# A change to a kernel

A Trainium2 kernel in raw Bass. Each change is traced through the code before it is run; then its result is given, and at the end why.

## The inputs

From the reference program:

~~~python
D_MODEL = 1024
BATCH = 1
SEQ = 512
DEPTH = 1
DEC_BATCH = 1
DEC_SEQ = 32
PAST_LEN = 256
CHUNK = 64
EPS = 1e-6
NEG = -1e30
N_HEADS_A = 16
N_KV_A = 4
GROUP_A = N_HEADS_A // N_KV_A
HEAD_DIM_A = D_MODEL // N_HEADS_A
WINDOW = 128
WIN_CHUNKS = WINDOW // CHUNK
BAND = (WIN_CHUNKS + 1) * CHUNK
N_HEADS_B = 4
DV_B = D_MODEL // N_HEADS_B
DK_B = DV_B // 2
GATE_RANK = 16
GATE_TAU = 16.0
GLA_BLOCK = 16
D_FF = (((8 * D_MODEL + 2) // 3 + 255) // 256) * 256
WA_Q = N_HEADS_A * HEAD_DIM_A
WA_KV = N_KV_A * HEAD_DIM_A
WB_K = N_HEADS_B * DK_B
WB_V = N_HEADS_B * DV_B
SPLIT_SIZES = (WA_Q, WA_KV, WA_KV, WB_K, WB_K, WB_V, WB_V, GATE_RANK, D_MODEL, D_MODEL)
SPLIT_POINTS = tuple(int(v) for v in np.cumsum(SPLIT_SIZES)[:-1])
P_IN = int(sum(SPLIT_SIZES))
kernel_name = "hybrid_swa_sink_gla_stream_step"
_drawn_inputs = setup_inputs
def setup_inputs(seed: int = 0) -> dict:
    key = jax.random.key(seed)
    ks = jax.random.split(key, 20)
    nrm = lambda k, shape, s: jax.random.normal(k, shape, jnp.float32) * s
    L = min(WINDOW, PAST_LEN)
    return {
        "x_prompt": nrm(ks[0], (BATCH, SEQ, D_MODEL), 1.0),
        "x_sample": nrm(ks[1], (DEC_BATCH, DEC_SEQ, D_MODEL), 1.0),
        "cache_swa_k": nrm(ks[2], (DEPTH, DEC_BATCH, L, N_KV_A, HEAD_DIM_A), 1.0),
        "cache_swa_v": nrm(ks[3], (DEPTH, DEC_BATCH, L, N_KV_A, HEAD_DIM_A), 1.0),
        "state_gla": nrm(ks[4], (DEPTH, DEC_BATCH, N_HEADS_B, DK_B, DV_B), 0.5),
        "w_in": nrm(ks[5], (DEPTH, D_MODEL, P_IN), D_MODEL ** -0.5),
        "w_a2": nrm(ks[6], (DEPTH, GATE_RANK, WB_K), GATE_RANK ** -0.5),
        "b_a": nrm(ks[7], (DEPTH, WB_K), 0.1),
        "g_q": 1.0 + nrm(ks[8], (DEPTH, HEAD_DIM_A), 0.02),
        "g_k": 1.0 + nrm(ks[9], (DEPTH, HEAD_DIM_A), 0.02),
        "sinks": nrm(ks[10], (DEPTH, N_HEADS_A), 0.5),
        "g_ob": 1.0 + nrm(ks[11], (DEPTH, DV_B), 0.02),
        "w_out": nrm(ks[12], (DEPTH, D_MODEL, D_MODEL), D_MODEL ** -0.5),
        "g_mix": 1.0 + nrm(ks[13], (DEPTH, D_MODEL), 0.02),
        "g_ffn": 1.0 + nrm(ks[14], (DEPTH, D_MODEL), 0.02),
        "w_gate": nrm(ks[15], (DEPTH, D_MODEL, D_FF), D_MODEL ** -0.5),
        "w_up": nrm(ks[16], (DEPTH, D_MODEL, D_FF), D_MODEL ** -0.5),
        "w_down": nrm(ks[17], (DEPTH, D_FF, D_MODEL), D_FF ** -0.5),
    }
def setup_inputs(seed=0):
    import zlib
    import numpy as np
    out = dict(_drawn_inputs(seed))
    spreads = {}
    factors = {'g_q': 40.533, 'sinks': 200.0, 'g_ob': 8.0, 'g_ffn': 4.048}
    for name, (base, spread) in spreads.items():
        noise = np.random.default_rng([zlib.crc32(name.encode()), seed]).standard_normal(out[name].shape)
        drawn = base * np.exp(spread * noise) if base else spread * noise
        out[name] = __import__('jax').numpy.asarray(drawn.astype(out[name].dtype))
    for name, factor in factors.items():
        out[name] = (out[name] * factor).astype(out[name].dtype)
    return out
~~~

## The kernel

This version passes the check below. Parts that the changes do not touch are left out, as marked.

~~~python
from contextlib import ExitStack
import numpy as np
import concourse.bass as bass
from concourse import mybir
F32 = mybir.dt.float32
F32R = mybir.dt.float32r
I32 = mybir.dt.int32
ALU = mybir.AluOpType
ACT = mybir.ActivationFunctionType
P = 128
D = 1024
SEQ = 512
DEC = 32
T = SEQ + DEC
TH = T // 2
KC = D // P
EPS = 1e-6
NEG = -1e30
HEADS_A, KV_A, HD = 16, 4, 64
CHUNK, WINDOW = 64, 128
HEADS_B, DK, DV = 4, 128, 256
# ... lines 22 to 28 left out
RING = 4
LN_EXP, EXP_TANH = "natural_log_exp_and_others", "exp_and_others"
TOK = [(j * P, P) for j in range(SEQ // P)] + [(SEQ, DEC)]
NJ = len(TOK)
SJ = NJ - 1
ROWS_ACT, ROWS_DVE = (0, 2, 4), (1, 3)
SCALE_ACT, SCALE_DVE = (0, 2), (1, 3, 4)
def input_tiles():
    tiles = [("a1", 0, [(O_A1, P)])]
    for h in range(HEADS_B):
# ... lines 39 to 42 left out
    tiles += [("qA", 4 * u + i, [(O_QA + (8 * u + i) * HD, HD), (O_QA + (8 * u + 4 + i) * HD, HD)])
# ... lines 44 to 53 left out
GU0, DN0 = [], []
_n = OUT0 + KC
for _m in FF_GROUPS:
    GU0.append(_n)
    DN0.append(_n + 2 * _m)
    _n += 2 * _m + KC
N_TILES = _n
N_SMALL = 9
USES = [2 if kind in ("vB", "vA", "kA", "qA") else 1 for kind, _, _ in IN_TILES]
USES += [1] * (N_TILES - N_IN)
POST_TILES = [n for n in range(N_IN) if USES[n] == 2]
def uses_before(n):
# ... lines 66 to 80 stand in the diff
        if n >= 1 and IN_TILES[n - 1][0] in ("kA", "qA"):
            order.append(("post", n - 1))
        order += [("gla", h) for h in range(HEADS_B) if n == gla_tile(h, 3)]
    return order
NORMS = norm_order()
def unit_shape(u):
# ... lines 87 to 90 left out
    return g, j, par, heads, TOK[j][1], lo, hi
def mixer_program(nc, x_prompt, x_sample, cache_k, cache_v, state, w_in, w_a2, b_a, g_q, g_k, sinks,
                  g_ob, w_out, g_mix, g_ffn, w_gate, w_up, w_down,
                  y_prompt, y_sample, nk_p, nv_p, ns_p, nk_s, nv_s, ns_s):
    with ExitStack() as ctx:
        def sem(name):
            return ctx.enter_context(nc.semaphore(name))
        def tensor(where, name, shape, dt=F32):
            return where.enter_context(nc.sbuf_tensor(name, shape, dt))
        h_hi = tensor(ctx, "h_hi", [P, KC, T], F32R)
        h_lo = tensor(ctx, "h_lo", [P, KC, T], F32R)
# ... lines 102 to 106 left out
        param = tensor(ctx, "param", [P, 24])
        eps = tensor(ctx, "eps", [P, 1])
        one = tensor(ctx, "one", [P, 1])
        sinkb = tensor(ctx, "sinkb", [P, HEADS_A])
# ... lines 111 to 113 left out
        rt = tensor(ctx, "rt", [P, T])
        rv = tensor(ctx, "rv", [P, T])
        G_MIX, G_FFN, B_A, G_OB, G_Q, G_K = 0, 8, 16, 20, 22, 23
# ... lines 117 to 127 left out
        prow = tensor(gla, "prow", [24, P])
        srow = tensor(gla, "srow", [1, HEADS_A])
# ... lines 130 to 138 left out
        S = tensor(gla, "S", [P, 3, DV])
# ... lines 140 to 156 left out
        prob = tensor(att_mem, "prob", [P, NB, 2, 2 * P])
# ... lines 158 to 160 left out
        mx = tensor(att_mem, "mx", [P, NB, 2])
        nm = tensor(att_mem, "nm", [P, NB, 2])
        sd = tensor(att_mem, "sd", [P, NB, 2])
        es = tensor(att_mem, "es", [P, NB, 2])
        sm = tensor(att_mem, "sm", [P, NB, 2])
        den = tensor(att_mem, "den", [P, NB, 2])
        rd = tensor(att_mem, "rd", [P, NB, 2])
# ... lines 168 to 172 left out
        xtok = tensor(rows, "xtok", [P, NJ, D])
# ... lines 174 to 181 left out
        ytok = tensor(ffn_work, "ytok", [P, 2, NJ, P])
        ffn_work.close()
        mix.close()
        f_mem = ExitStack()
        f_hi = tensor(f_mem, "f_hi", [P, KC, T], F32R)
        f_lo = tensor(f_mem, "f_lo", [P, KC, T], F32R)
        f_mem.close()
# ... lines 189 to 194 stand in the diff
            return ap.rearrange("p (b n) -> p b n", b=2)
        wload = [sem(f"wload{r}") for r in range(RING)]
        w_split = sem("w_split")
        pool_step = sem("pool_step")
# ... lines 199 to 201 left out
        in_x = [sem(f"in_x{j}") for j in range(NJ)]
        in_small = sem("in_small")
# ... lines 204 to 207 left out
        act_step = sem("act_step")
        dve_step = sem("dve_step")
        setup_pe = sem("setup_pe")
        param_ok = sem("param_ok")
        x_sq = sem("x_sq")
        x_sums = sem("x_sums")
        x_root = sem("x_root")
        x_scaled = sem("x_scaled")
        x_turned = sem("x_turned")
        h_hi_ok = sem("h_hi_ok")
        h_ok = sem("h_ok")
        r_ok = sem("r_ok")
        norm_done = sem("norm_done")
        z_done = sem("z_done")
        z_abs = sem("z_abs")
# ... lines 223 to 236 left out
        gla_norm = sem("gla_norm")
# ... lines 238 to 271 left out
        @block.sync
        def _(sp):
            def load_rows(js):
                for j in js:
# ... lines 276 to 282 stand in the diff
                at = 0
                for col, width in runs:
                    src = w_in[0, :, col:col + width].rearrange("(k p) n -> p k n", p=P)
# ... lines 286 to 293 stand in the diff
                                     (vc[:, :], cache_v[0, 0].rearrange("t h d -> t (h d)")),
                                     (Sin[:, :, :], state[0, 0].rearrange("h k v -> k h v"))]:
                        sp.dma_start(dst, src).then_inc(in_caches, 16)
            def stream(n0, turns, source, kc=KC):
# ... lines 298 to 306 left out
            load_rows(range(NJ))
            stream(OUT0 + RING, KC // RING - 1, lambda i, t: block_of(w_out, 0, KC, (i + 1) * (RING * P) + t * P))
            f0 = 0
            for g, m in enumerate(FF_GROUPS):
                stream(GU0[g], 2 * m // RING, lambda i, t: block_of(
                    (w_gate, w_up)[t % 2], 0, KC, i * (2 * P) + (f0 + t // 2) * P))
                stream(DN0[g], KC // RING, lambda i, t: block_of(
# ... lines 314 to 316 left out
        def _(pool):
# ... lines 318 to 324 left out
            pool.affine_select(out=cmask[:, :], in_=cmask[:, :], compare_op=ALU.is_ge, fill=0.0,
                               base=0, pattern=[[1, P]], channel_multiplier=-1).then_inc(pool_step, 1)
            pool.wait_ge(pool_step, 3)
# ... lines 328 to 333 stand in the diff
            for n in range(RING):
                pool.wait_ge(hi_done, n + 1)
                low_part(n)
            with pool.Fori(1, N_TILES // RING) as i:
# ... lines 338 to 340 left out
            for n in range(N_TILES // RING * RING, N_TILES):
# ... lines 342 to 344 left out
        def _(pe):
            def chunk(slot, ps, kc, last, b_hi, b_lo):
                for b in range(2):
# ... lines 348 to 351 left out
                    mm = pe.matmul(o, w_lo[:, slot, kc, :], b_hi[:, kc, cols], start=False, stop=(kc == last))
                return mm
            pe.wait_ge(const_pool, 1)
            pe.wait_ge(const_dve, 1)
            pe.wait_ge(in_small, 16 * N_SMALL)
            pe.transpose(XB[0][:, 0:24], prow[:, :], ident[0:24, 0:24])
            pe.matmul(XB[1][:, 0:HEADS_A], ones[0:1, :], srow[:, :], start=True, stop=True).then_inc(setup_pe, 1)
# ... lines 359 to 371 stand in the diff
                pe.wait_ge(in_caches, 16 * 4)
                pe.wait_ge(h_ok, KC)
                if h >= 2:
                    pe.wait_ge(z_free, h - 1)
                for b in range(2):
                    mm = pe.matmul(X[h % 2][:, 512 * b:512 * b + TH], wa2[:, h * DK:(h + 1) * DK],
                                   a1T[:, b * TH:(b + 1) * TH], start=True, stop=True)
                mm.then_inc(z_done, 1)
            def second_use(n):
                ps = G[n % 2]
                pe.wait_ge(set_free[n % 2], uses_before(n) + 1)
                if IN_TILES[n][0] in ("vB", "vA"):
                    for j, (t0, nt) in enumerate(TOK):
                        mm = pe.transpose(ps[0:nt, j * P:(j + 1) * P], raw[:, n % 2, t0:t0 + nt], ident[:, :])
                else:
                    for b in range(2):
                        for r in (slice(0, HD), slice(HD, P)):
                            mm = pe.matmul(ps[r, 512 * b:512 * b + TH], ones[r, 0:HD],
                                           sq[r, n % 2, b * TH:(b + 1) * TH], start=True, stop=True)
                mm.then_inc(post_done, 1)
            def gla_scores(h):
                pe.wait_ge(gla_in, h + 1)
                pe.wait_ge(z_free, HEADS_B)
                if h >= 1:
                    pe.wait_ge(gla_norm, h)
                for c in range(NJ - 1):
                    k = slice(c * P, (c + 1) * P)
                    pe.matmul(XB[0][:, k], kL[:, k], qL[:, k], start=True, stop=True)
                    pe.matmul(XB[1][0:64, c * P + 64:(c + 1) * P], x64[:, c * P:c * P + 64],
                              x64[:, c * P + 64:(c + 1) * P], start=True, stop=True)
                    for a in (0, 64):
                        pe.matmul(XB[1][a:a + 32, c * P + a + 32:c * P + a + 64], x32[:, c * P + a:c * P + a + 32],
# ... lines 404 to 407 left out
                pe.transpose(XB[2][0:DEC, P:2 * P], kT[:, h % 2, s], ident[:, :]).then_inc(gla_att, 1)
# ... lines 409 to 419 left out
            def gla_outputs(h):
                pe.wait_ge(gla_state, h + 1)
                for f in range(2):
# ... lines 423 to 430 left out
                    mm = pe.matmul(XB[f][:, 0:DEC], Sin[:, h, v], qT[:, h % 2, SEQ:T], start=False, stop=True)
                mm.then_inc(gla_out, 1)
            def gla_squares(h):
                pe.wait_ge(gla_sq, h + 1)
                for b in range(2):
                    for f in range(2):
                        mm = pe.matmul(X[0][:, 512 * b:512 * b + TH], ones[:, :],
                                       sq[:, f, b * TH:(b + 1) * TH], start=(f == 0), stop=(f == 1))
                mm.then_inc(gla_ssq, 1)
            def keys_out():
                pe.wait_ge(norm_done, NORMS.index(("post", TILE_OF["kA", 1])) + 1)
                pe.wait_ge(gla_norm, HEADS_B)
                for u in range(2):
                    pe.transpose(XB[0][:, u * P:(u + 1) * P], kAT[:, u, SEQ - P:SEQ], ident[:, :])
                    pe.transpose(XB[1][0:DEC, u * P:(u + 1) * P], kAT[:, u, SEQ:T], ident[:, :])
                    mm = pe.transpose(XB[2][:, u * P:(u + 1) * P], kc_tok[:, u * P:(u + 1) * P], ident[:, :])
                mm.then_inc(kt_done, 1)
            def unit_scores(u):
# ... lines 449 to 455 left out
                t0 = TOK[j][0]
                for a, head in enumerate(heads):
                    q = qAT[hf, 4 * (g // 2) + head % 4, t0:t0 + nq]
                    o = XB[u % 2][0:nq, a * 2 * P:(a + 1) * 2 * P]
                    if j == SJ:
                        pe.matmul(o[:, 0:P], q, kcT[hf, g // 2, :], start=True, stop=True)
                        mm = pe.matmul(o[:, P:P + DEC], q, kAT[hf, g // 2, SEQ:T], start=True, stop=True)
                    else:
                        mm = pe.matmul(o[:, lo:hi], q, kAT[hf, g // 2, t0 - P + lo:t0 - P + hi],
                                       start=True, stop=True)
                mm.then_inc(qk_done, 1)
            def unit_turn(u):
# ... lines 468 to 471 left out
                for a in range(2):
                    for kt in range(lo // P, 2):
                        nk = min(hi - kt * P, P)
                        c0 = (2 * a + kt) * P
                        mm = pe.transpose(XB[2][0:nk, c0:c0 + nq], prob[0:nq, u % NB, a, kt * P:kt * P + nk],
                                          ident[0:nq, 0:nq])
                mm.then_inc(pt_done, 1)
            def unit_values(u):
# ... lines 480 to 483 left out
                o = XB[3][par * HD:(par + 1) * HD, 0:2 * P].rearrange("p (a n) -> p a n", a=2)[:, :, 0:nq]
                for kt in range(lo // P, 2):
                    nk = min(hi - kt * P, P)
                    if j == SJ:
                        v = vc[:, g * HD:(g + 1) * HD] if kt == 0 else vA[0:nk, SJ, g * HD:(g + 1) * HD]
                    else:
                        v = vA[:, j - 1 + kt, g * HD:(g + 1) * HD]
                    mm = pe.matmul(o, v, probT[0:nk, u % 2, :, kt, 0:nq], start=(kt == lo // P), stop=(kt == 1))
                mm.then_inc(pv_done, 1)
# ... lines 493 to 500 stand in the diff
                put(n + 1, 3, second_use, n)
# ... lines 502 to 509 stand in the diff
                if u < NU:
                    put(n, k, unit_scores, u)
                if LAG_T <= u < NU + LAG_T:
                    put(n, k, unit_turn, u - LAG_T)
                if u >= LAG_V:
                    put(n, k, unit_values, u - LAG_V)
            for n in range(N_IN):
# ... lines 517 to 519 left out
                for kc in range(KC):
                    if n == 0:
                        pe.wait_ge(h_ok, kc + 1)
                    mm = chunk(n % RING, G[n % 2], kc, KC - 1, h_hi, h_lo)
                    if kc == KC - 1:
                        mm.then_inc(gemm_done, 1)
                    for step, args in beside.get((n, kc), ()):
                        step(*args)
            def turn_residual(i):
                if i == 0:
                    for j in range(NJ):
# ... lines 531 to 534 left out
                for j, (t0, nt) in enumerate(TOK):
                    mm = pe.transpose(X[0][:, t0:t0 + nt], xtok[0:nt, j, i * P:(i + 1) * P], ident[0:nt, 0:nt])
                mm.then_inc(xt_done, 1)
            for i in range(KC):
# ... lines 539 to 541 left out
                for kc in range(KC):
                    if i == 0:
                        pe.wait_ge(m_lo_ok, kc + 1)
                    mm = chunk(n % RING, G[n % 2], kc, KC - 1, h_hi, h_lo)
                    if kc == KC - 1:
                        mm.then_inc(gemm_done, 1)
# ... lines 548 to 551 left out
            def turn_rows(i):
# ... lines 553 to 556 left out
                for j, (t0, nt) in enumerate(TOK):
                    mm = pe.transpose(X[i % 2][0:nt, j * P:(j + 1) * P], x2T[:, i, t0:t0 + nt], ident[:, :])
                mm.then_inc(yt_done, 1)
            for n in range(GU0[0], GU0[0] + RING):
                pe.wait_ge(w_split, n + 1)
                pe.wait_ge(set_free[n % 2], uses_before(n))
                for kc in range(KC):
                    if n == GU0[0]:
                        pe.wait_ge(f_ok, kc + 1)
                    mm = chunk(n % RING, G[n % 2], kc, KC - 1, f_hi, f_lo)
                    if kc == KC - 1:
                        mm.then_inc(gemm_done, 1)
                    if n == GU0[0] and kc == KC - 1:
                        pe.wait_ge(x2_sum, KC)
                        for b in range(2):
                            mm = pe.matmul(X[1][:, 512 * b:512 * b + TH], ones[:, :],
                                           rv[:, b * TH:(b + 1) * TH], start=True, stop=True)
                        mm.then_inc(x2_ssq, 1)
            for g, m in enumerate(FF_GROUPS):
                with pe.Fori(1 if g == 0 else 0, 2 * m // RING) as i:
                    for t in range(RING):
# ... lines 578 to 580 left out
                        for kc in range(KC):
                            mm = chunk(n % RING, G[n % 2], kc, KC - 1, f_hi, f_lo)
                        mm.then_inc(gemm_done, 1)
                before = sum(FF_GROUPS[:g])
                if g < len(FF_GROUPS) - 1:
                    with pe.Fori(0, KC // RING) as i:
                        for t in range(RING):
# ... lines 588 to 590 left out
                            for kc in range(m):
                                if t == 0:
                                    pe.wait_ge(mid_ok, before + kc + 1)
                                mm = chunk(n % RING, G[n % 2], kc, m - 1, h_hi, h_lo)
                            mm.then_inc(gemm_done, 1)
                else:
                    for i in range(KC):
                        n = DN0[g] + i
                        pe.wait_ge(w_split, n + 1)
                        pe.wait_ge(set_free[n % 2], uses_before(n))
                        for kc in range(m):
                            if i == 0:
                                pe.wait_ge(mid_ok, before + kc + 1)
                            mm = chunk(n % RING, G[n % 2], kc, m - 1, h_hi, h_lo)
                        mm.then_inc(gemm_done, 1)
# ... lines 606 to 609 left out
        def _(act):
            steps = [0]
            def link(ins):
                steps[0] += 1
                ins.then_inc(act_step, 1)
                act.wait_ge(act_step, steps[0])
            def high_part(n, turn=None):
                slot = n % RING
                if turn is None:
                    act.wait_ge(wload[slot], 32 * (n // RING + 1))
                    if n >= RING:
                        act.wait_ge(gemm_done, n - RING + 1)
                else:
# ... lines 623 to 640 stand in the diff
                nt = TOK[j][1]
                act.wait_ge(in_x[j], 16)
                if k >= 2:
# ... lines 644 to 667 stand in the diff
                    act.wait_ge(z_ln, h)
                act.activation(h2(tB[:, 0:T]), halves(X[h % 2]), ACT.Abs,
                               bias=param[:, B_A + h:B_A + h + 1]).then_inc(z_abs, 1)
                act.wait_ge(z_abs, h + 1)
                link(act.activation(tB[:, 0:T], tB[:, 0:T], ACT.Exp, scale=-1.0))
# ... lines 673 to 675 left out
            def gla_exps(h, part):
                if part == 1:
                    act.wait_ge(d_ok, 5 * h + 4)
                    act.activation(tB[:, 0:T], tA[:, 0:T], ACT.Exp, scale=1.0 / TAU).then_inc(e_ok, 1)
                    act.wait_ge(d_ok, 5 * h + 5)
                    act.activation(tC[:, :].rearrange("p (c n) -> p c n", n=P), CB[:, h, :, 1:P + 1],
                                   ACT.Exp, scale=1.0 / TAU).then_inc(e_ok, 1)
# ... lines 683 to 685 left out
                act.wait_ge(cum_ok, HEADS_B)
                act.activation(dec[:, h % 2, :], CB[:, h, :, P], ACT.Exp, scale=1.0 / TAU).then_inc(e_ok, 1)
                act.wait_ge(d_ok, 5 * h + 1)
                act.activation(tB[:, 0:T], tA[:, 0:T], ACT.Exp, scale=1.0 / TAU).then_inc(e_ok, 1)
                act.activation(tC[:, 0:T], tA[:, 0:T], ACT.Exp, scale=-1.0 / TAU).then_inc(e_ok, 1)
                act.wait_ge(d_ok, 5 * h + 2)
                act.activation(tB[:, 0:SEQ], tA[:, 0:SEQ], ACT.Exp, scale=1.0 / TAU).then_inc(e_ok, 1)
                act.wait_ge(d_ok, 5 * h + 3)
                act.activation(tC[:, 0:SEQ], tA[:, 0:SEQ], ACT.Exp, scale=1.0 / TAU).then_inc(e_ok, 1)
            def gla_copy_keys(h):
                act.wait_ge(gla_att, h + 1)
                link(act.activation(kot[:, 0:4, :], XB[3].rearrange("p (c n) -> p c n", c=4), ACT.Copy))
                act.activation(kot[0:DEC, SJ, :], XB[2][0:DEC, P:2 * P], ACT.Copy).then_inc(gla_kot, 1)
# ... lines 699 to 707 left out
            def root():
                link(act.activation(rs[:, :], rv[:, :], ACT.Ln))
                act.activation(rt[:, :], rs[:, :], ACT.Exp, scale=-0.5).then_inc(r_ok, 1)
# ... lines 711 to 716 left out
            def read_out(n):
# ... lines 718 to 721 left out
                if kind == "a1":
                    act.activation(h2(a1T[:, :]), ps[0:RANK], ACT.Copy).then_inc(set_free[s], 1)
                elif kind in ("kB", "qB"):
                    if i >= 2:
                        act.wait_ge(gla_out, i - 1)
                    dst = (kT if kind == "kB" else qT)[:, i % 2, :]
                    act.activation(h2(dst), ps, ACT.Copy,
                                   scale=1.0 if kind == "kB" else float(DK) ** -0.5).then_inc(set_free[s], 1)
                elif kind in ("vB", "vA"):
                    free_raw(n)
                    act.activation(h2(raw[:, s, :]), ps, ACT.Copy).then_inc(set_free[s], 1)
                elif kind in ("kA", "qA"):
                    free_raw(n)
                    act.wait_ge(gla_ssq, sum(gla_tile(h, 2) < n for h in range(HEADS_B)))
                    link(act.activation(h2(sq[:, s, :]), ps, ACT.Square))
                    act.activation(h2(raw[:, s, :]), ps, ACT.Copy).then_inc(set_free[s], 1)
                elif kind == "ga":
                    if i == 0:
                        act.wait_ge(gla_norm, HEADS_B)
                        for r in range(2):
                            act.wait_ge(s_out[r], 32 * HEADS_B // 2)
                    act.activation(h2(gaT[:, i, :]), ps, ACT.Tanh, scale=0.5).then_inc(set_free[s], 1)
                elif kind == "rb":
                    if i >= 1:
                        act.wait_ge(set_free[s], uses_before(n))
                    act.activation(h2(th[:, 0, :]), ps, ACT.Tanh, scale=0.5).then_inc(tanh_ok, 1)
                elif kind == "gb":
                    if i >= 1:
                        act.wait_ge(gb_used, i)
                    act.activation(h2(th[:, 1, :]), ps, ACT.Tanh, scale=0.5).then_inc(set_free[s], 1)
            def keys_out():
# ... lines 753 to 755 left out
                act.activation(kout[0:DEC, 1, :], XB[1][0:DEC, 0:2 * P], ACT.Copy).then_inc(kt_out, 1)
# ... lines 757 to 776 left out
            def unit_copy(u):
# ... lines 778 to 781 left out
                src = XB[2].rearrange("p (a k n) -> p a k n", a=2, k=2)
                if j < SJ and lo == 0:
                    act.activation(probT[:, u % 2, :, :, :], src, ACT.Copy).then_inc(pt_copied, 1)
                    return
                for kt in range(lo // P, 2):
                    nk = min(hi - kt * P, P)
                    ins = act.activation(probT[0:nk, u % 2, :, kt, 0:nq], src[0:nk, :, kt, 0:nq], ACT.Copy)
                ins.then_inc(pt_copied, 1)
            def slot(u):
                if 0 <= u < NU:
                    unit_exp(u)
                if LAG_T <= u < NU + LAG_T:
                    unit_copy(u - LAG_T)
            def merged_high_part(i):
                act.wait_ge(m_ok, i + 1)
                act.activation(h_hi[:, i, :], obT[:, i, :], ACT.Copy).then_inc(m_hi_ok, 1)
            for n in range(N_IN):
                if 1 <= n <= HEADS_B:
                    gate_logs(n - 1)
                if n >= 1 and IN_TILES[n - 1][0] in ("kA", "qA"):
                    act.wait_ge(set_free[(n - 1) % 2], uses_before(n - 1) + 2)
                    root()
# ... lines 804 to 812 stand in the diff
                if n == N_IN - 1:
                    act.wait_ge(gemm_done, N_IN)
# ... lines 815 to 820 stand in the diff
                for h in range(HEADS_B):
                    if n == gla_tile(h, 2):
                        states_out(h)
                        gla_copy_out(h)
                for h in range(HEADS_B):
                    for part in range(2):
                        if n == GLA_INPUTS[h] + part:
                            gla_exps(h, part)
                if n == KEYS_OUT:
                    keys_out()
            for i in range(EARLY, KC):
                merged_high_part(i)
            high_part(N_IN - 1 + RING)
            act.wait_ge(out_sem, 64)
            for i in range(KC):
# ... lines 836 to 839 left out
                act.activation(xTi[:, i % 2, :], X[0][:, 0:T], ACT.Copy).then_inc(xt_ok, 1)
# ... lines 841 to 844 left out
                act.activation(f_hi[:, i, :], x2g[:, i % 2, :], ACT.Copy).then_inc(f_hi_ok, 1)
                high_part(n + RING)
            act.preload_act_table_set(LN_EXP)
            act.wait_ge(norm_done, len(NORMS) + 1)
            root()
            act.preload_act_table_set(EXP_TANH)
            before = 0
            for g, m in enumerate(FF_GROUPS):
                with act.Fori(0, m // 2) as i:
                    for r in range(2):
                        n = GU0[g] + 2 * r
                        act.wait_ge(set_free[n % 2], i * 2 + (uses_before(n) + 1))
                        act.activation(ft[:, r, :], fg[:, r, :], ACT.Tanh, scale=0.5).then_inc(silu_ok, 1)
                        high_part(n + RING, i)
                        act.wait_ge(set_free[(n + 1) % 2], i * 2 + (uses_before(n + 1) + 1))
                        act.activation(h_hi[:, bass.ds(i * 2 + r, 1), :], fa[:, r:r + 1, :], ACT.Copy)\
                            .then_inc(mid_hi_ok, 1)
                        high_part(n + 1 + RING, i)
                before += m
                if g < len(FF_GROUPS) - 1:
# ... lines 865 to 874 stand in the diff
                link(act.activation(ytok[:, i % 2, 0:4, :], X[i % 2][:, 0:SEQ].rearrange("p (j n) -> p j n", n=P),
                                    ACT.Copy))
                act.activation(ytok[0:DEC, i % 2, SJ, :], X[i % 2][0:DEC, SEQ:SEQ + P], ACT.Copy).then_inc(y_ok, 1)
                act.wait_ge(y_ok, i + 1)
                c = slice(i * P, (i + 1) * P)
# ... lines 880 to 885 stand in the diff
        def _(dve):
            steps = [0]
            def link(ins):
                steps[0] += 1
                ins.then_inc(dve_step, 1)
                dve.wait_ge(dve_step, steps[0])
            def refine(x, r, t, done=None):
                link(dve.scalar_tensor_tensor(out=t, in0=x, scalar=-0.5, in1=r, op0=ALU.mult, op1=ALU.mult))
                link(dve.tensor_tensor(t, t, r, ALU.mult))
                ins = dve.scalar_tensor_tensor(out=r, in0=t, scalar=1.5, in1=r, op0=ALU.add, op1=ALU.mult)
# ... lines 896 to 900 left out
            dve.memset(rv[:, 0:NJ], 1.0).then_inc(const_dve, 1)
            link(dve.memset(one[:, :], 1.0))
            dve.memset(eps[:, :], EPS).then_inc(const_dve, 1)
# ... lines 904 to 931 stand in the diff
            dve.wait_ge(const_pool, 2)
            link(dve.tensor_scalar(rs[:, 0:2 * P], dist[:, :], -1.0, None, ALU.mult))
            link(dve.tensor_tensor(dist[:, :], dist[:, :], rs[:, 0:2 * P], ALU.max))
            def gate_sums(h):
# ... lines 936 to 938 left out
                dve.tensor_scalar(h2(tA[:, 0:T]), halves(X[h % 2]), param[:, B_A + h:B_A + h + 1], 0.0,
# ... lines 940 to 945 left out
                dve.tensor_tensor_scan(CB[:, h, :, :].rearrange("p c n -> p (c n)"),
                                       reset[:, :, :].rearrange("p c n -> p (c n)"),
                                       lab[:, :, :].rearrange("p c n -> p (c n)"), 0.0,
                                       ALU.mult, ALU.add).then_inc(cum_ok, 1)
            def gla_inputs(h, part):
# ... lines 951 to 973 left out
                if part == 0:
# ... lines 975 to 979 left out
                    dve.wait_ge(cum_ok, HEADS_B)
# ... lines 981 to 999 left out
                dve.tensor_tensor(x2, halves_of(P, q[:, 0:SEQ])[1], e2, ALU.mult).then_inc(d_ok, 1)
# ... lines 1001 to 1004 left out
                dve.tensor_tensor(q, q, tC[:, 0:T], ALU.mult).then_inc(gla_in, 1)
            def gla_mask(h):
# ... lines 1007 to 1014 left out
                dve.tensor_tensor(att[0:DEC, SJ, 0:DEC], XB[2][0:DEC, 0:DEC], cmask[0:DEC, 0:DEC],
                                  ALU.mult).then_inc(gla_masked, 1)
            def gla_states(h):
# ... lines 1018 to 1022 left out
                for c in range(1, 4):
                    dst = S[:, c, :] if c < 3 else Sfin[:, h % 2, :]
                    link(dve.scalar_tensor_tensor(out=dst, in0=S[:, c - 1, :], scalar=dec[:, h % 2, c:c + 1],
                                                  in1=add(c), op0=ALU.mult, op1=ALU.add))
                dve.scalar_tensor_tensor(out=Ssmp[:, h % 2, :], in0=Sin[:, h, :], scalar=dec[:, h % 2, SJ:SJ + 1],
                                         in1=XB[3][:, 0:DV], op0=ALU.mult, op1=ALU.add).then_inc(gla_state, 1)
            def mean_square(ps, scale, read):
                dve.tensor_scalar(h2(rv[:, :]), halves(ps), scale, EPS, ALU.mult, ALU.add).then_inc(*read)
            def gla_norms(h):
# ... lines 1032 to 1034 left out
                dve.wait_ge(gla_norm, h + 1)
# ... lines 1036 to 1042 left out
            def second_use(n):
# ... lines 1044 to 1046 left out
                if kind in ("vB", "vA"):
                    dst = vB[:, (i // 2) % 2] if kind == "vB" else vA
                    f = slice((i % 2) * P, (i % 2) * P + P)
                    link(dve.tensor_copy(dst[:, 0:4, f], ps[:, 0:SEQ].rearrange("p (j n) -> p j n", n=P)))
                    dve.tensor_copy(dst[0:DEC, SJ, f], ps[0:DEC, SEQ:SEQ + P]).then_inc(set_free[s], 1)
                else:
# ... lines 1053 to 1056 left out
                    dst, g = (kAT, G_K) if kind == "kA" else (qAT, G_Q)
                    dve.scalar_tensor_tensor(out=dst[:, i, :], in0=raw[:, s, :], scalar=param[:, g:g + 1],
                                             in1=rt[:, :], op0=ALU.mult, op1=ALU.mult).then_inc(norm_done, 1)
            def biases(pair):
                if pair == 0:
                    for r in range(2):
                        dve.wait_ge(s_out[r], 32 * HEADS_B // 2)
                    dve.wait_ge(gla_ssq, HEADS_B)
# ... lines 1065 to 1071 left out
            def unit_max(u):
# ... lines 1073 to 1075 left out
                if u >= NB:
                    dve.wait_ge(pt_done, u - NB + 1)
# ... lines 1078 to 1096 left out
            def unit_out(u):
# ... lines 1098 to 1104 left out
                src = XB[3][r, 0:2 * P].rearrange("p (a n) -> p a n", a=2)[:, :, 0:nq]
# ... lines 1106 to 1114 left out
            def gates(n):
# ... lines 1116 to 1123 left out
                elif kind == "gb":
                    dve.wait_ge(set_free[s], uses_before(n) + 1)
                    dve.scalar_tensor_tensor(out=rbu[:, :], in0=th[:, 1, :], scalar=1.0, in1=rbu[:, :],
                                             op0=ALU.add, op1=ALU.mult).then_inc(gb_used, 1)
                    dve.wait_ge(gb_used, i + 1)
                    link(dve.tensor_tensor(obT[:, i, :], obT[:, i, :], rbu[:, :], ALU.mult))
            def merge(i):
                dve.wait_ge(oa_ok, 2 * NJ * (i // 2 + 1))
# ... lines 1132 to 1183 left out
            for i in range(KC):
# ... lines 1185 to 1192 left out
                dve.tensor_scalar(x2g[:, i % 2, :], x2T[:, i, :], param[:, G_FFN + i:G_FFN + i + 1], None,
                                  ALU.mult).then_inc(f_in, 1)
# ... lines 1195 to 1207 left out
            for g, m in enumerate(FF_GROUPS):
# ... lines 1209 to 1235 left out
                with dve.Fori(0, KC // RING) as i:
                    for t in range(RING):
# ... lines 1238 to 1240 left out
                        dve.tensor_tensor(x, halves(G[n % 2]), x, ALU.add).then_inc(set_free[n % 2], 1)
# ... lines 1242 to 1260 left out
~~~

## The check

Each version is built for the chip and then run in the instruction-level simulator with its race detector on. The run must end, and the outputs must be finite and agree with the reference within bounds. A version can fail by a data race, a semaphore race, a deadlock, NaN or inf, wrong values, a read of memory that it has not written, or a refusal by the build. The simulator fills memory that was never written with NaN and refuses most reads of bytes that still belong to an earlier tile.

## Change 1, to the kernel above

~~~diff
--- before.py
+++ after.py
@@ -66,15 +66,15 @@
     return sum(USES[m] for m in range(n % 2, n, 2))
 UNITS = [(g, j, par) for g in range(KV_A) for j in range(NJ) for par in range(2)]
 NU = len(UNITS)
-NB = 3
-LAG_T, LAG_V = 2, 3
+NB = 4
+LAG_T, LAG_V = 3, 4
 UNIT0 = TILE_OF["ga", 1]
-EARLY = 2
+EARLY = 4
 KEYS_OUT = TILE_OF["qA", 2]
 BIAS0 = TILE_OF["qA", 1]
 def gla_tile(h, step):
     return 7 + 4 * h + (0, 1, 1, 2)[step]
-GLA_INPUTS = [max(3 + 4 * h, HEADS_B) for h in range(HEADS_B)]
+GLA_INPUTS = [max(3 + 4 * h, HEADS_B + 1) for h in range(HEADS_B)]
 def norm_order():
     order = []
     for n in range(N_IN + 1):
@@ -189,6 +189,7 @@
         G = [ctx.enter_context(nc.psum_tensor(f"G{s}", [P, 2 * 512], F32)) for s in range(2)]
         X = [ctx.enter_context(nc.psum_tensor(f"X{s}", [P, 2 * 512], F32)) for s in range(2)]
         XB = [X[b // 2][:, 512 * (b % 2):512 * (b % 2) + 512] for b in range(4)]
+        TURNED = [X[0], X[1], G[1]]
         def halves(ps):
             return ps[:, :].rearrange("p (b n) -> p b n", b=2)[:, :, 0:TH]
         def h2(ap):
@@ -276,7 +277,7 @@
                     t0, nt = TOK[j]
                     src = x_sample[0] if j == SJ else x_prompt[0, t0:t0 + nt, :]
                     sp.dma_start(xtok[0:nt, j, :], src).then_inc(in_x[j], 16)
-            load_rows([0])
+            load_rows(range(NJ))
             for n, (_kind, _i, runs) in enumerate(IN_TILES):
                 if n >= RING:
                     sp.wait_ge(w_split, n - RING + 1)
@@ -286,8 +287,6 @@
                     sp.dma_start(wraw[:, n % RING, :, at:at + width], src).then_inc(
                         wload[n % RING], 32 // len(runs))
                     at += width
-                if n == 0:
-                    load_rows(range(1, NJ))
                 if n == RING - 1:
                     for dst, src in [(wa2[:, :], w_a2[0]),
                                      (kc_tok[:, :], cache_k[0, 0].rearrange("t h d -> t (h d)")),
@@ -328,6 +327,15 @@
             cm = cmask[:, :].rearrange("p (b n) -> p b n", b=4)
             pool.affine_select(out=cm, in_=cm, compare_op=ALU.is_ge, fill=0.0, base=0,
                                pattern=[[-32, 4], [0, 32]], channel_multiplier=1).then_inc(const_pool, 1)
+            for dst, src in [
+                    (prow[G_MIX:G_MIX + 8, :], g_mix[0].rearrange("(r n) -> r n", n=P)),
+                    (prow[G_FFN:G_FFN + 8, :], g_ffn[0].rearrange("(r n) -> r n", n=P)),
+                    (prow[B_A:B_A + 4, :], b_a[0].rearrange("(r n) -> r n", n=P)),
+                    (prow[G_OB:G_OB + 2, :], g_ob[0].rearrange("(r n) -> r n", n=P)),
+                    (prow[G_Q:G_Q + 1, 0:HD], g_q), (prow[G_Q:G_Q + 1, HD:P], g_q),
+                    (prow[G_K:G_K + 1, 0:HD], g_k), (prow[G_K:G_K + 1, HD:P], g_k),
+                    (srow[:, :], sinks)]:
+                pool.dma_start(dst, src).then_inc(in_small, 16)
             def low_part(slot):
                 pool.tensor_tensor(w_lo[:, slot, :, :], wraw[:, slot, :, :],
                                    w_hi[:, slot, :, :].bitcast(F32), ALU.subtract).then_inc(w_split, 1)
@@ -359,13 +367,15 @@
             pe.wait_ge(param_ok, 1)
             pe.wait_ge(x_scaled, NJ)
             def turn_input(c):
-                if c >= 2:
-                    pe.wait_ge(h_ok, c - 1)
+                if c == KC // 2:
+                    pe.wait_ge(x_scaled, 2 * NJ)
+                if c >= 3:
+                    pe.wait_ge(h_ok, c - 2)
                 for j, (t0, nt) in enumerate(TOK):
-                    mm = pe.transpose(X[c % 2][:, t0:t0 + nt], xtok[0:nt, j, c * P:(c + 1) * P],
+                    mm = pe.transpose(TURNED[c % 3][:, t0:t0 + nt], xtok[0:nt, j, c * P:(c + 1) * P],
                                       ident[0:nt, 0:nt])
                 mm.then_inc(x_turned, 1)
-            for c in range(2):
+            for c in range(3):
                 turn_input(c)
             def gate_logits(h):
                 pe.wait_ge(set_free[0], 1)
@@ -493,8 +503,8 @@
             beside = {}
             def put(n, k, step, *args):
                 beside.setdefault((n, k), []).append((step, args))
-            for c in range(2, KC):
-                put(0, c - 2, turn_input, c)
+            for c in range(3, KC):
+                put(0, c - 3, turn_input, c)
             for h in range(HEADS_B):
                 put(1 + h, 3, gate_logits, h)
             for n in POST_TILES:
@@ -502,8 +512,8 @@
             for h in range(HEADS_B):
                 put(gla_tile(h, 0), 3, gla_scores, h)
                 put(gla_tile(h, 1), 1, gla_updates, h)
-                put(gla_tile(h, 2), 7, gla_outputs, h)
-                put(gla_tile(h, 3), 5, gla_squares, h)
+                put(gla_tile(h, 2) + 1, 1, gla_outputs, h)
+                put(gla_tile(h, 3), 7, gla_squares, h)
             put(KEYS_OUT, 7, keys_out)
             for u in range(NU + LAG_V):
                 n, k = UNIT0 + u // 2, 3 + 4 * (u % 2)
@@ -623,18 +633,6 @@
                     act.wait_ge(wload[slot], turn * 32 + 32 * (n // RING + 1))
                     act.wait_ge(gemm_done, turn * RING + (n - RING + 1))
                 act.activation(w_hi[:, slot, :, :], wraw[:, slot, :, :], ACT.Copy).then_inc(hi_done, 1)
-            small_loads = [
-                (prow[G_MIX:G_MIX + 8, :], g_mix[0].rearrange("(r n) -> r n", n=P)),
-                (prow[G_FFN:G_FFN + 8, :], g_ffn[0].rearrange("(r n) -> r n", n=P)),
-                (prow[B_A:B_A + 4, :], b_a[0].rearrange("(r n) -> r n", n=P)),
-                (prow[G_OB:G_OB + 2, :], g_ob[0].rearrange("(r n) -> r n", n=P)),
-                (prow[G_Q:G_Q + 1, 0:HD], g_q), (prow[G_Q:G_Q + 1, HD:P], g_q),
-                (prow[G_K:G_K + 1, 0:HD], g_k), (prow[G_K:G_K + 1, HD:P], g_k),
-                (srow[:, :], sinks),
-            ]
-            assert len(small_loads) == N_SMALL
-            for dst, src in small_loads:
-                act.dma_start(dst, src).then_inc(in_small, 16)
             act.preload_act_table_set(LN_EXP)
             act.wait_ge(const_dve, 3)
             for k, j in enumerate(ROWS_ACT):
@@ -644,24 +642,24 @@
                     act.wait_ge(x_sq, k - 1)
                 act.activation(G[k % 2][0:nt, :], xtok[0:nt, j, :], ACT.Square,
                                accum_out=rv[0:nt, j:j + 1]).then_inc(x_sq, 1)
-                if k == 1:
-                    high_part(0)
             act.wait_ge(x_sq, len(ROWS_ACT))
             act.wait_ge(x_sums, len(ROWS_DVE))
             link(act.activation(rs[:, 0:NJ], rv[:, 0:NJ], ACT.Ln, scale=1.0 / D, bias=eps[:, :]))
             act.activation(rt[:, 0:NJ], rs[:, 0:NJ], ACT.Exp, scale=-0.5).then_inc(r_ok, 1)
+            high_part(0)
             act.wait_ge(x_root, 1)
-            for j in SCALE_ACT:
-                nt = TOK[j][1]
-                act.activation(xtok[0:nt, j, :], xtok[0:nt, j, :], ACT.Copy, scale=rt[0:nt, j:j + 1])\
-                    .then_inc(x_scaled, 1)
+            for part in range(2):
+                for j in SCALE_ACT:
+                    x = xtok[0:TOK[j][1], j, part * D // 2:(part + 1) * D // 2]
+                    act.activation(x, x, ACT.Copy, scale=rt[0:TOK[j][1], j:j + 1]).then_inc(x_scaled, 1)
             act.wait_ge(param_ok, 1)
             for c in range(KC):
-                if 1 <= c - 1 < RING:
-                    high_part(c - 1)
+                if c in (3, 6):
+                    high_part(c // 3)
                 act.wait_ge(x_turned, c + 1)
-                act.activation(h_hi[:, c, :], X[c % 2][:, 0:T], ACT.Copy,
+                act.activation(h_hi[:, c, :], TURNED[c % 3][:, 0:T], ACT.Copy,
                                scale=param[:, G_MIX + c:G_MIX + c + 1]).then_inc(h_hi_ok, 1)
+            high_part(3)
             def gate_logs(h):
                 act.wait_ge(z_done, h + 1)
                 if h >= 1:
@@ -804,9 +802,6 @@
                 for h in range(HEADS_B):
                     if n == gla_tile(h, 0):
                         gla_copy_keys(h)
-                    if n == gla_tile(h, 3):
-                        act.wait_ge(gla_norm, h + 1)
-                        root()
                 if n == TILE_OF["ga", 0]:
                     act.preload_act_table_set(EXP_TANH)
                 slot(2 * (n - UNIT0))
@@ -815,6 +810,10 @@
                     for i in range(EARLY):
                         merged_high_part(i)
                 read_out(n)
+                for h in range(HEADS_B):
+                    if n == gla_tile(h, 3):
+                        act.wait_ge(gla_norm, h + 1)
+                        root()
                 if n < N_IN - 1:
                     high_part(n + RING)
                 slot(2 * (n - UNIT0) + 1)
@@ -865,10 +864,7 @@
                     with act.Fori(0, KC // RING) as i:
                         for t in range(RING):
                             high_part(DN0[g] + t + RING, i)
-                else:
-                    for n in range(DN0[g] + RING, N_TILES):
-                        high_part(n)
-            for i in range(KC):
+            def rows_out(i):
                 act.wait_ge(yt_done, i + 1)
                 if i >= 2:
                     act.wait_ge(y_out[i % 2], 32 * (i // 2))
@@ -880,6 +876,12 @@
                 act.dma_start(y_prompt[0, :, c].rearrange("(j p) n -> p j n", p=P), ytok[:, i % 2, 0:4, :])\
                     .then_inc(y_out[i % 2], 16)
                 act.dma_start(y_sample[0, :, c], ytok[0:DEC, i % 2, SJ, :]).then_inc(y_out[i % 2], 16)
+            for i in range(KC):
+                if DN0[-1] + RING + i < N_TILES:
+                    high_part(DN0[-1] + RING + i)
+                if i >= 1:
+                    rows_out(i - 1)
+            rows_out(KC - 1)
             for s in range(2):
                 act.wait_ge(y_out[s], 32 * KC // 2)
         @block.vector
@@ -904,28 +906,29 @@
             link(dve.memset(lab[:, :, :], 0.0))
             link(dve.memset(reset[:, :, :], 1.0))
             link(dve.memset(reset[:, :, 0], 0.0))
-            dve.wait_ge(setup_pe, 1)
-            link(dve.tensor_copy(param[:, :], XB[0][:, 0:24]))
-            link(dve.tensor_scalar(param[:, G_Q:G_Q + 1], param[:, G_Q:G_Q + 1], HD ** -0.5, None, ALU.mult))
-            link(dve.tensor_scalar(param[:, G_OB:G_OB + 2], param[:, G_OB:G_OB + 2], 0.25, None, ALU.mult))
-            dve.tensor_copy(sinkb[:, :], XB[1][:, 0:HEADS_A]).then_inc(param_ok, 1)
             for k, j in enumerate(ROWS_DVE):
                 dve.wait_ge(in_x[j], 16)
                 if k >= 1:
                     dve.wait_ge(x_sums, k)
                 dve.tensor_tensor_reduce(X[1][:, :], xtok[:, j, :], xtok[:, j, :], 1.0, 0.0, ALU.mult, ALU.add,
                                          rv[:, j:j + 1]).then_inc(x_sums, 1)
+            dve.wait_ge(setup_pe, 1)
+            link(dve.tensor_copy(param[:, :], XB[0][:, 0:24]))
+            link(dve.tensor_scalar(param[:, G_Q:G_Q + 1], param[:, G_Q:G_Q + 1], HD ** -0.5, None, ALU.mult))
+            link(dve.tensor_scalar(param[:, G_OB:G_OB + 2], param[:, G_OB:G_OB + 2], 0.25, None, ALU.mult))
+            dve.tensor_copy(sinkb[:, :], XB[1][:, 0:HEADS_A]).then_inc(param_ok, 1)
             dve.wait_ge(r_ok, 1)
             link(dve.tensor_scalar(rv[:, 0:NJ], rv[:, 0:NJ], 1.0 / D, EPS, ALU.mult, ALU.add))
             refine(rv[:, 0:NJ], rt[:, 0:NJ], rs[:, 0:NJ], x_root)
             dve.wait_ge(x_root, 1)
-            for j in SCALE_DVE:
-                nt = TOK[j][1]
-                dve.tensor_scalar(xtok[0:nt, j, :], xtok[0:nt, j, :], rt[0:nt, j:j + 1], None, ALU.mult)\
-                    .then_inc(x_scaled, 1)
+            for part in range(2):
+                for j in SCALE_DVE:
+                    x = xtok[0:TOK[j][1], j, part * D // 2:(part + 1) * D // 2]
+                    dve.tensor_scalar(x, x, rt[0:TOK[j][1], j:j + 1], None, ALU.mult).then_inc(x_scaled, 1)
+            dve.wait_ge(param_ok, 1)
             for c in range(KC):
                 dve.wait_ge(h_hi_ok, c + 1)
-                dve.scalar_tensor_tensor(out=h_lo[:, c, :], in0=X[c % 2][:, 0:T],
+                dve.scalar_tensor_tensor(out=h_lo[:, c, :], in0=TURNED[c % 3][:, 0:T],
                                          scalar=param[:, G_MIX + c:G_MIX + c + 1],
                                          in1=h_hi[:, c, :].bitcast(F32), op0=ALU.mult, op1=ALU.subtract)\
                     .then_inc(h_ok, 1)
~~~

### Trace

1. Hunks in order.
- Constants: NB 3→4, LAG_T/LAG_V 2,3→3,4, EARLY 2→4, GLA_INPUTS floor 4→5. They touch the NB-deep attention tensors, `beside` and the m_ok waits.
- `TURNED = [X[0], X[1], G[1]]`: a third PSUM set for the input turn.
- SP: all x rows are loaded before the weights (in_x, wload).
- Pool: nine small loads move there from ACT (prow, srow, in_small).
- PE: `turn_input` goes three deep, with a wait of `2 * NJ` on x_scaled at c=4.
- `beside`: turns start at c=3; gla_outputs and gla_squares move later.
- ACT: the small loads are gone, high_part(0..3) are placed anew, scaling is in two halves, h_hi reads TURNED, `root` moves after read_out.
- ACT tail: high_part and `rows_out` are interleaved.
- DVE: the param block follows the row sums, scaling is in two halves, param_ok is waited, h_lo reads TURNED.

2. Constants. By `gla_tile`, steps 0, 1, 2, 3 fall on tiles 7, 8, 8, 9 plus 4h. GLA_INPUTS becomes 5, 7, 11, 15 where it was 4, 7, 11, 15, still ahead of gla_scores at 7, 11, 15, 19. Does NB=4 match the distances? `unit_max` waits `pt_done, u - NB + 1`: for u=4 that is pt_done ≥ 1, and unit_turn(0) sits in slot 3, before slot 4. probT is indexed `u % 2` while turn and values are one slot apart, the same distance as before. The waits in unit_turn and unit_values are left out. The prob tensor grows by 2 KiB per partition; the SBUF total cannot be formed from the printed lines.

3. Small loads. The Pool list has G_MIX, G_FFN, B_A, G_OB, two G_Q, two G_K and sinks: 9, equal to N_SMALL. PE waits `16 * N_SMALL`, the full total, so completion order among the loads is immaterial. Shapes and dtypes are those of the removed list, and an uncast Pool DMA is legal. The loads depend on nothing from PE, so no cycle forms. The old ACT DMAs carried no waits of their own.

4. SP. load_rows(range(5)) increments one in_x per row, then tile 0 goes to wload[0]. ACT's high_part(0) waits wload[0] ≥ 32, and SP blocks only at n=4 on w_split ≥ 1, which needs high_part(0). ACT reaches that after r_ok, which needs only rows, sums and DVE's opening memsets (const_dve ≥ 3). No cycle.

5. DVE's param block. The row sums write `X[1][:, :]`, while PE's setup writes XB[0] and XB[1], both halves of X[0] since `XB[b] = X[b // 2]`. The banks are disjoint, so delaying the param reads leaves the setup data intact. The sums need in_x[1] and in_x[3] only. PE touches X next at turn_input(0), after param_ok ≥ 1. This placement holds.

6. TURNED[2] = G[1]. ACT's Squares write G[0], G[1], G[0] for k=0, 1, 2. All complete at x_sq ≥ 3, before any ACT scale. PE enters G[1] at turn_input(2), after x_scaled ≥ 5. Must ACT have contributed by then? DVE can give up to 6 alone, but DVE needs r_ok, and r_ok follows `act.wait_ge(x_sq, len(ROWS_ACT))`. The Squares are therefore ordered before DVE's increments too.

7. Reuse of the three sets. turn_input(3) waits h_ok ≥ 1, turn_input(5) waits h_ok ≥ 3, turn_input(7) waits h_ok ≥ 5. h_ok is DVE's last read of set c, and that read follows h_hi_ok, ACT's read. Tile 0 accumulates in G[0], which is not in TURNED. Tile 1 writes G[1] only after tile 0 waited h_ok ≥ 8. The turns stand at kc = c-3, so chunk kc has its h_ok source issued earlier (c=7 at kc=4). ACT's high_part(1) at c=3 and high_part(2) at c=6 wait only for loads. No deadlock appears here.

8. The split scaling. Producers are ACT: `for part in range(2): for j in SCALE_ACT`, rows 0, 2, giving 2 + 2 increments; and DVE: rows 1, 3, 4, giving 3 + 3. Both use `.then_inc(x_scaled, 1)`. The total is 10. PE still has `pe.wait_ge(x_scaled, NJ)`, 5, before turn_input(0..2), then `pe.wait_ge(x_scaled, 2 * NJ)` at c=4. Is 5 the same as "all first halves are scaled"? Before the change 5 was the full total, so it identified all increments. Now it can be ACT 2 + DVE 3 (the intended set), ACT 1 + DVE 4, ACT 0 + DVE 5, ACT 3 + DVE 2 or ACT 4 + DVE 1. Does anything hold an engine back between its parts? Neither loop has a wait between part 0 and part 1, and in these loops neither engine waits for the other. Nothing closes the question.

9. Follow a likely schedule. After r_ok ACT issues high_part(0), a copy of 8·128 = 1024 elements per partition, by the Trainium skill's ScalarE timing about 1 µs, and possibly longer for wload[0]. DVE meanwhile refines five-column tensors, raises x_root and starts scaling. Its fp32 SBUF tensor_scalar on 512 columns can run at two elements per cycle, roughly a third of a µs each, against about 0.6 µs for an ACT scale. DVE can thus post rows 1, 3, 4 of part 0 and row 1 of part 1, four increments, while ACT has posted row 0 alone. x_scaled reads 5 and row 2, columns 0:512, is still being rewritten by ACT.

10. Consequence. If param_ok is set, as DVE raises it before scaling, PE proceeds. turn_input(0) reads `xtok[0:nt, j, 0:128]` for all j, row 2 among them. That read is unordered with ACT's in-place write. The root is the semaphore: wait value 5 can be met by different increments. The wait at c=4 for 10 is a full total and sound, but it comes after turns 0 to 3 have read.

11. GLA moves. gla_outputs(0) is at tile 9, k=1, and gla_squares(0) at tile 9, k=7. ACT runs gla_copy_out(0) after read_out(8); its wait lines are left out. PE's tile 9 needs w_split ≥ 10, whose high_part(9) ran at n=5. ACT's root after read_out(9) waits gla_norm ≥ 1, downstream of squares issued before tile 9 ended. read_out of kA/qA waits gla_ssq counts for gla_tile(h,2) < n, and those squares lie within tile n. No cycle is visible.

12. Tail. high_part(DN0[-1]+4+i) exists for i=0..3 and waits gemm_done for tile DN0[-1]+i. rows_out(i-1) follows. rows_out(7) comes last, so all eight blocks leave. The order is consistent with the PE output loop as far as printed. EARLY=4 takes m_ok up to 4 before read_out of the last tile; the DVE merge order is left out.

13. Weighing. The ambiguous x_scaled wait is certain in the code on every schedule and is met in the input phase, before any GLA or attention work. The data race on xtok is its consequence. Forecast: the run is expected to be stopped for a semaphore race at PE's wait for x_scaled ≥ 5, with a data race report on xtok as the nearest alternative.

Verdict before the run: it fails with a semaphore race (chance of passing: 4 in 100).

### Result

The version failed with a semaphore race.

~~~text
SemaphoreRace: PE (I-502) waits for semaphore $127 x_scaled >= 5, which can be met by DVE (I-7618) (incremented it to 1), DVE (I-7619) (incremented it to 2), DVE (I-7620) (incremented it to 3), DVE (I-7621) (incremented it to 4), DVE (I-7622) (incremented it to 5) and also by DVE (I-7618) (incremented it to 1), Activation (I-6281) (incremented it to 7), Activation (I-6282) (incremented it to 8), Activation (I-6283) (incremented it to 9), Activation (I-6284) (incremented it to 10): on hardware the wait may pass after either.
~~~

## Trying a fix

Step 8 found this fault: PE's x_scaled >= 5 can be met by DVE I-7618 to I-7622, or by I-7618 with Activation I-6281 to I-6284. A repair needs one semaphore per column half, so that NJ is each half's full total.

~~~diff
--- before.py
+++ after.py
@@ -214,5 +214,5 @@
         x_sums = sem("x_sums")
         x_root = sem("x_root")
-        x_scaled = sem("x_scaled")
+        x_scaled = [sem(f"x_scaled{part}") for part in range(2)]
         x_turned = sem("x_turned")
         h_hi_ok = sem("h_hi_ok")
@@ -366,8 +366,8 @@
             pe.matmul(XB[1][:, 0:HEADS_A], ones[0:1, :], srow[:, :], start=True, stop=True).then_inc(setup_pe, 1)
             pe.wait_ge(param_ok, 1)
-            pe.wait_ge(x_scaled, NJ)
+            pe.wait_ge(x_scaled[0], NJ)
             def turn_input(c):
                 if c == KC // 2:
-                    pe.wait_ge(x_scaled, 2 * NJ)
+                    pe.wait_ge(x_scaled[1], NJ)
                 if c >= 3:
                     pe.wait_ge(h_ok, c - 2)
@@ -652,5 +652,5 @@
                 for j in SCALE_ACT:
                     x = xtok[0:TOK[j][1], j, part * D // 2:(part + 1) * D // 2]
-                    act.activation(x, x, ACT.Copy, scale=rt[0:TOK[j][1], j:j + 1]).then_inc(x_scaled, 1)
+                    act.activation(x, x, ACT.Copy, scale=rt[0:TOK[j][1], j:j + 1]).then_inc(x_scaled[part], 1)
             act.wait_ge(param_ok, 1)
             for c in range(KC):
@@ -925,5 +925,5 @@
                 for j in SCALE_DVE:
                     x = xtok[0:TOK[j][1], j, part * D // 2:(part + 1) * D // 2]
-                    dve.tensor_scalar(x, x, rt[0:TOK[j][1], j:j + 1], None, ALU.mult).then_inc(x_scaled, 1)
+                    dve.tensor_scalar(x, x, rt[0:TOK[j][1], j:j + 1], None, ALU.mult).then_inc(x_scaled[part], 1)
             dve.wait_ge(param_ok, 1)
             for c in range(KC):
~~~

Each half now receives exactly 2 increments from ACT and 3 from DVE, so a count of 5 names them all. Turns 0 to 3 read only columns 0:512 and turns 4 to 7 only 512:1024. One more semaphore is taken, which likely fits. The remaining risk is a hidden fault in the deeper attention pipeline or the moved GLA steps, whose left-out waits cannot be checked; a pass remains the likelier result. Chance of passing: 77 in 100.

The patched version passed the check.

The run confirms that 5 on each half's semaphore names one set of increments; it was not run on a chip. The patch cures the fault and gives up none of the change. "A repair needs one semaphore per column half" is too narrow: one per engine, awaited at 2 and 3, then at 4 and 6, also separates the halves. The doubt about the left-out waits is settled by the pass, for the simulator.

## Why change 1 failed

The deciding rule is the message's: one wait value must not be reachable by different sets of increments. Before the change 5 was the full total, 2 from ACT and 3 from DVE, so only one set met it, and the order between the engines did not matter. A chip could be harmed, depending on timing: the code lets PE transpose `xtok` rows not yet scaled, which would give wrong values (not run).

The trace in hindsight. The forecast was right. Step 8 decided it: its split "ACT 0 + DVE 5" is the first set in the message, and "ACT 4 + DVE 1" the second.

Step 11 is false in "squares issued before tile 9 ended": `put(gla_tile(h, 3), 7, gla_squares, h)` runs after chunk 7, the last, has already been given its `gemm_done` increment. Its clause "those squares lie within tile n" is too narrow as well: `gla_tile(h, 2) < n` also counts heads whose squares stand in a tile before n. The absence of a cycle depends on neither clause.

Steps 2, 11 and 12 rested partly on left-out lines. The pass of the patched version settles their doubts about space, the GLA order, the tail and EARLY for the simulator, as the patch leaves those lines alone. The `xtok` race of step 10 has the same root, and the patched version lacks it.

To carry over. When work signalled by two engines on one semaphore is split into phases, check that every intermediate wait value can be met by only one set of increments; a value that was the full total before the split no longer is.
